# A change to a kernel

A Trainium2 kernel in Tile. Each change is traced through the code before it is run; then its result is given, and at the end why.

## The inputs

From the reference program:

~~~python
D_MODEL = 1024
BATCH = 1
SEQ = 256
DEPTH = 1
HEAD_DIM = 64
RWKV_HEADS = 12
RWKV_WIDTH = RWKV_HEADS * HEAD_DIM
DECAY_LORA = 64
ICLR_LORA = 64
GATE_LORA = 128
ATTN_GROUPS = ((128, 1), (512, 4), (2048, 16))
HEADS_PER_GROUP = 4
ATTN_HEADS = HEADS_PER_GROUP * len(ATTN_GROUPS)
ATTN_WIDTH = ATTN_HEADS * HEAD_DIM
ATTN_OUT_WIDTH = HEADS_PER_GROUP * HEAD_DIM
ATTN_BLOCK = 128
ROPE_THETA = 10000.0
D_FF = -(-8 * D_MODEL // (3 * 256)) * 256
SHIFT_WIDTH = 3 * RWKV_WIDTH + DECAY_LORA + ICLR_LORA + GATE_LORA
IN_WIDTH = SHIFT_WIDTH + 3 * ATTN_WIDTH + 2 * D_MODEL
NORM_EPS = 1e-6
GN_EPS = 64e-5
DEPTH_2 = 2
N_META = 16
BLOCK = 128
N_PAD = BLOCK - N_META
FOX_HEADS = 8
FOX_HEAD_DIM = D_MODEL // 16
FOX_WIDTH = FOX_HEADS * FOX_HEAD_DIM
GLA_HEADS = 4
GLA_WIDTH = D_MODEL // 2
GLA_DV = GLA_WIDTH // GLA_HEADS
GLA_DK = GLA_DV // 2
GLA_KWIDTH = GLA_HEADS * GLA_DK
GLA_GATE_RANK = 16
GLA_GATE_TEMP = 16.0
D_FF_2 = ((8 * D_MODEL // 3 + 127) // 128) * 128
def setup_inputs(seed=0):
    out = dict(first_inputs(seed))
    for name, value in second_inputs(seed + 1).items():
        if name != "x":
            out[name + "_2"] = value
    return out
def setup_inputs(seed=0):
    import zlib
    import numpy as np
    out = dict(_drawn_inputs(seed))
    spreads = {}
    factors = {'w2': 8.0,
     'lnx_b': 4.845,
     'g_gla_out_2': 11.777,
     'g_post_ffn1_2': 3.055,
     'g_pre_ffn2_2': 4.045,
     'g_post_ffn2_2': 5.836,
     'b_f_2': 46.968,
     'g_post_mix_2': 3.161}
    for name, (base, spread) in spreads.items():
        noise = np.random.default_rng([zlib.crc32(name.encode()), seed]).standard_normal(out[name].shape)
        drawn = base * np.exp(spread * noise) if base else spread * noise
        out[name] = __import__('jax').numpy.asarray(drawn.astype(out[name].dtype))
    for name, factor in factors.items():
        out[name] = (out[name] * factor).astype(out[name].dtype)
    return out
~~~

## The kernel

This version passes the check below. Parts that the changes do not touch are left out, as marked.

~~~python
import numpy as np
from contextlib import ExitStack
import concourse.bass as bass
import concourse.tile as tile
from concourse import mybir
from concourse.masks import make_identity
F32 = mybir.dt.float32
F32R = mybir.dt.float32r
AF = mybir.ActivationFunctionType
ALU = mybir.AluOpType
AX = mybir.AxisListType
PSUM = bass.MemoryType.PSUM
P = 128
D = 1024
KT = 8
DFF = 2816
FT = 22
EPS = 1e-6
NM = 16
class Net:
    def __init__(self, tc, I, O):
        self.tc, self.nc, self.I, self.O = tc, tc.nc, I, O
        self.n = 0
        self.set_, self.set_load, self.set_users = None, None, []
        self.bg = None
    def dbg(self, name, ap):
        pass
    def nm(self, s):
        self.n += 1
        return f"{s}_{self.n}"
    def setup(self, ctx):
        tc, nc = self.tc, self.nc
        self.cp = ctx.enter_context(tc.tile_pool(name="const", bufs=1))
        self.wp = ctx.enter_context(tc.tile_pool(name="wts", bufs=1))
        self.gp = ctx.enter_context(tc.tile_pool(name="glob", bufs=1))
        self.pp = ctx.enter_context(tc.tile_pool(name="ps", bufs=1, space=PSUM))
        self.ident = self.cp.tile([P, P], F32, name="ident")
        make_identity(nc, self.ident)
        self.ones = self.cp.tile([P, P], F32, name="ones")
        nc.vector.memset(self.ones, 1.0)
        self.h = self.cp.tile([P, KT, 272], F32, name="h")
        cv = self.cp.tile([P, 3], F32, name="cv")
        self.eps, self.pln2, self.gne = [cv[:, i:i + 1] for i in range(3)]
        for t_, v in ((self.eps, EPS), (self.pln2, float(10.0 * np.log(2.0))), (self.gne, 64e-5)):
            nc.vector.memset(t_, v)
    def ev(self, shape=(P, 272), dt=F32, tag="ev", bufs=8):
        return self.gp.tile(list(shape), dt, tag=tag, name=self.nm(tag), bufs=bufs)
    def big(self, shape, dt=F32):
        return self.sp.tile(list(shape), dt, tag="big", name=self.nm("big"), bufs=7)
    def xt(self, T):
        return self.gp.tile([P, KT, T], F32R, tag="x", name=self.nm("x"), bufs=2)
    def psmm(self, shape=(P, 512)):
        return self.pp.tile(list(shape), F32, tag="mm", name=self.nm("mm"), bufs=4)
    def psx(self, shape=(P, 512)):
        return self.pp.tile(list(shape), F32, tag="px", name=self.nm("px"), bufs=4)
    def wload(self, src, k, c):
        raw = self.wp.tile([P, k, c], F32, tag="raw", name=self.nm("raw"), bufs=3)
        self.nc.sync.dma_start(raw, src)
        return raw
    def wsplit(self, raw, k, c0, c=P):
        hi = self.wp.tile([P, k, c], F32R, tag="whi", name=self.nm("whi"), bufs=4)
        lo = self.wp.tile([P, k, c], F32R, tag="wlo", name=self.nm("wlo"), bufs=4)
        r = raw[:, :, c0:c0 + c]
        self.nc.scalar.activation(hi, r, AF.Copy)
        self.nc.vector.tensor_tensor(lo, r, hi.bitcast(F32), op=ALU.subtract)
        return hi, lo
    def wview(self, w, k0, k, c0, c):
        return w[k0 * P:(k0 + k) * P, c0:c0 + c].rearrange("(k p) n -> p k n", p=P)
    def mm3(self, ps, w, x, ks, first, last, kx0=0, t0=0, T=None):
        hi, lo = w
        n = len(ks)
        for i, k in enumerate(ks):
            xh, xl = x(kx0 + k)
            if T is not None:
                xh, xl = xh[:, t0:t0 + T], xl[:, t0:t0 + T]
            m = self.nc.tensor.matmul
            m(ps, hi[:, k, :], xh, start=first and i == 0, stop=False)
            m(ps, hi[:, k, :], xl, start=False, stop=False)
            m(ps, lo[:, k, :], xh, start=False, stop=last and i == n - 1)
    def load_x(self, x):
        nc = self.nc
        xt = self.gp.tile([P, 2, D], F32, tag="fgb", name="xtok", bufs=1)
        nc.sync.dma_start(xt, x.rearrange("(a p) d -> p a d", p=P))
        for k in range(KT):
            p_ = self.psx((P, 256))
            for a in range(2):
                nc.tensor.transpose(p_[:, a * P:(a + 1) * P], xt[:, a, k * P:(k + 1) * P], self.ident)
            nc.vector.tensor_copy(self.h[:, k, NM:], p_)
    def load_meta(self):
        nc = self.nc
        mt = self.wp.tile([16, D], F32, tag="raw", name="mt", bufs=3)
        nc.gpsimd.dma_start(mt, self.I["meta_tokens_2"])
        p_ = self.psx((P, P))
        for k in range(KT):
            nc.tensor.transpose(p_[:, k * 16:(k + 1) * 16], mt[:, k * P:(k + 1) * P], self.ident[:16, :16])
        nc.vector.tensor_copy(self.h[:, :, :NM], p_.rearrange("p (k t) -> p k t", k=KT))
    def proj(self, w, x, c0, n, T, t0, out):
        m = 0
        while m < n:
            c = min(2, n - m)
            raw = self.wload(self.wview(w, 0, KT, c0 + m * P, c * P), KT, c * P)
            for s in range(c):
                p_ = self.psmm((P, T))
                self.mm3(p_, self.wsplit(raw, KT, s * P), x, range(KT), True, True, t0=t0, T=T)
                out(m + s, p_)
            m += c
            if self.bg is not None:
                next(self.bg, None)
    def rstd(self, ss_ps, T, scale=1.0 / D, bias=None, out=None):
        nc = self.nc
        r = self.gp.tile([P, T], F32, tag="rstd", name=self.nm("rstd"), bufs=2) if out is None else out
        self.act(r, ss_ps, AF.Ln, bias=self.eps if bias is None else bias, scale=scale)
        self.act(r, r, AF.Exp, scale=-0.5)
        return r
    def act(self, out, in_, func, **kw):
        tc, nc = self.tc, self.nc
        name = {AF.Exp: "natural_log_exp_and_others", AF.Ln: "natural_log_exp_and_others",
                AF.Silu: "silu_and_others", AF.Sigmoid: "sigmoid_and_others"}.get(func)
        if name is None:
            assert func == AF.Tanh
            name = self.set_ if self.set_ in ("silu_and_others", "sigmoid_and_others") else "silu_and_others"
        dep = mybir.DependencyInfo(mybir.DependencyClass.NoSync, mybir.DependencyReason.DATA)
        if name != self.set_:
            ld = nc.scalar.preload_act_table_set(name).ins
            for i in self.set_users + ([self.set_load] if self.set_load is not None else []):
                tc.add_manual_dep(ld, i.name, dep, reason="table")
            self.set_, self.set_load, self.set_users = name, ld, []
        i = nc.scalar.activation(out, in_, func, **kw).ins
        tc.add_manual_dep(i, self.set_load.name, dep, reason="table")
        self.set_users.append(i)
    def prenorm(self, h, g, T):
        nc = self.nc
        xh, xl = self.xt(T), self.xt(T)
        acc = self.ev((P, T), tag="acc", bufs=2)
        for k in range(KT):
            self.prenorm_k(h, g, T, k, xh, xl, acc)
        return self.prenorm_end(xh, xl, acc, T)
    def to_next(self, g, h, T, f, row=None):
        nc = self.nc
        st = []
        def after(k):
            if k == 0:
                st.extend([self.xt(T + (2 if row is not None else 0)) for _ in range(2)])
                st.append(self.ev((P, T), tag="acc", bufs=2))
                if row is not None:
                    a, b = [t_[:, :, T:T + 1].rearrange("p k o -> p (k o)") for t_ in st[:2]]
                    nc.scalar.activation(a, row(), AF.Copy)
                    nc.vector.tensor_tensor(b, row(), a.bitcast(F32), op=ALU.subtract)
                    for t_ in st[:2]:
                        nc.gpsimd.memset(t_[:, :, T + 1:].bitcast(F32), 0.0)
            self.prenorm_k(h, g() if callable(g) else g, T, k, *st)
        f(after)
        return self.prenorm_end(*st, T)
    def prenorm_k(self, h, g, T, k, xh, xl, acc):
        nc = self.nc
        nc.scalar.activation(xh[:, k, :T], h[:, k, :], AF.Copy, scale=g[:, k:k + 1])
        nc.vector.scalar_tensor_tensor(xl[:, k, :T], h[:, k, :], g[:, k:k + 1], xh[:, k, :T].bitcast(F32),
                                       op0=ALU.mult, op1=ALU.subtract)
        if k == 0:
            nc.scalar.activation(acc, h[:, k, :], AF.Square)
        else:
            sq = self.ev((P, T))
            nc.scalar.activation(sq, h[:, k, :], AF.Square)
            nc.vector.tensor_add(acc, acc, sq)
    def prenorm_end(self, xh, xl, acc, T):
        ss = self.psx((P, T))
        self.nc.tensor.matmul(ss, self.ones, acc, start=True, stop=True)
        r = self.rstd(ss, T)
        return (lambda k: (xh[:, k, :], xl[:, k, :])), r
    def ffn(self, x, rstd, w_in, w_out, T, g_post, h, after, extra=0):
# ... lines 171 to 201 left out
    def proj_post(self, w, kgs, x, T, g, h, after):
        nc = self.nc
        fg = self.gp.tile([P, KT, T], F32, tag="fgb", name=self.nm("fgb"), bufs=1)
        acc = None
        ss = None
        for cp in range(4):
            raws = [self.wload(self.wview(w, k0, kn, cp * 256, 256), kn, 256) for k0, kn in kgs]
            for s in range(2):
                m = 2 * cp + s
                p_ = self.psmm((P, T))
                for raw, (k0, kn) in zip(raws, kgs):
                    self.mm3(p_, self.wsplit(raw, kn, s * P), x, range(kn), k0 == 0, k0 + kn == kgs[-1][0] + kgs[-1][1], kx0=k0)
                sq = self.ev((P, T), tag="acc", bufs=2) if m == 0 else self.ev((P, T))
                nc.scalar.activation(sq, p_, AF.Square)
                nc.scalar.activation(fg[:, m, :], p_, AF.Copy, scale=g[:, m:m + 1])
                if m == 0:
                    acc = sq
                elif m < KT - 1:
                    nc.vector.tensor_add(acc, acc, sq)
                else:
                    ss = self.psx((P, T))
                    nc.tensor.matmul(ss, self.ones, acc, start=True, stop=False)
                    nc.tensor.matmul(ss, self.ones, sq, start=False, stop=True)
        r = self.rstd(ss, T)
        for k in range(KT):
            t = self.ev((P, T))
            nc.vector.tensor_mul(t, fg[:, k, :], r)
            nc.vector.tensor_add(h[:, k, :], h[:, k, :], t)
            after(k)
    def merge(self, parts, T):
        nc = self.nc
        yh, yl = self.xt(T), self.xt(T)
        for cp in range(4):
            raws = [self.wload(self.wview(w, 0, kn, cp * 256, 256), kn, 256) for w, kn, _, _ in parts]
            for s in range(2):
                m = 2 * cp + s
                ys = []
                for raw, (_, kn, o, gate) in zip(raws, parts):
                    p_ = self.psmm((P, T))
                    self.mm3(p_, self.wsplit(raw, kn, s * P), o, range(kn), True, True)
                    y = self.ev((P, T))
                    nc.vector.scalar_tensor_tensor(y, gate[:, m, :], 1.0, p_, op0=ALU.add, op1=ALU.mult)
                    ys.append(y)
                nc.vector.tensor_add(ys[0], ys[0], ys[1])
                nc.scalar.activation(yh[:, m, :], ys[0], AF.Copy, scale=0.5)
                nc.vector.scalar_tensor_tensor(yl[:, m, :], ys[0], 0.5, yh[:, m, :].bitcast(F32),
                                               op0=ALU.mult, op1=ALU.subtract)
        return lambda k: (yh[:, k, :], yl[:, k, :])
RW = 768
NP = 6
E05 = float(np.exp(-0.5))
def consts1():
    c = {}
    f = np.arange(P)[:, None] % 64
# ... lines 256 to 278 left out
class Block1(Net):
    def start1(self, C):
        nc, cp, I = self.nc, self.cp, self.I
        T = 256
        rows = {}
        tiles = []
# ... lines 285 to 302 left out
        for pr, n in tiles:
            pt = self.psx((P, P))
            nc.tensor.transpose(pt[:, :n], pr[:n, :], self.ident[:n, :n])
            pc = cp.tile([P, n], F32, name=self.nm("pcol"))
# ... lines 307 to 309 left out
        self.sc = cp.tile([P, KT], F32, name="silu_c")
        self.act(self.sc, c1["c"], AF.Silu)
        self.mod = cp.tile([P, 48], F32, name="mod")
        h = self.h[:, :, NM:]
        self.h1 = h
        for _ in self.modulation([0, 4, 1, 5, 2, 6, 3, 7]):
# ... lines 316 to 325 left out
        xn = self.gp.tile([P, KT, T], F32, tag="fgb", name=self.nm("xn"), bufs=1)
        for k in range(KT):
            nc.vector.tensor_mul(xn[:, k, :], h[:, k, :], r)
        g1 = cp.tile([P, KT], F32, name="g1")
        nc.vector.scalar_tensor_tensor(g1, self.mod[:, 8:16], 1.0, c1["g_pre_mix"], op0=ALU.add, op1=ALU.mult)
        xh, xl = self.xt(T), self.xt(T)
        for k in range(KT):
            nc.vector.tensor_scalar(xn[:, k, :], xn[:, k, :], g1[:, k:k + 1], self.mod[:, k:k + 1], op0=ALU.mult, op1=ALU.add)
            nc.scalar.activation(xh[:, k, :], xn[:, k, :], AF.Copy)
            nc.vector.tensor_tensor(xl[:, k, :], xn[:, k, :], xh[:, k, :].bitcast(F32), op=ALU.subtract)
        self.dbg("h", xh.bitcast(F32))
        return lambda k: (xh[:, k, :], xl[:, k, :])
    def modulation(self, cols):
        nc = self.nc
        for c in cols:
            raw = self.wload(self.wview(self.I["w_ada"][0], 0, KT, c * 256, 256), KT, 256)
            ps = self.psmm((P, 256))
            for k in range(KT):
                g = 32 * (k % 4)
                nc.tensor.matmul(ps[g:g + 32, :], self.sc[:, k:k + 1].to_broadcast([P, 32]), raw[:, k, :],
                                 start=k < 4, stop=k >= 4, tile_position=(0, g))
            row = self.ev((P, 256))
            nc.vector.tensor_copy(row, ps)
            pt = self.psmm((P, 2, P))
            for j in range(2):
                nc.tensor.transpose(pt[:, j, :], row[:, j * P:(j + 1) * P], self.ident)
            m = self.mod[:, 2 * c:2 * c + 2]
            nc.vector.tensor_reduce(m, pt[:, :, 0:P:32], axis=AX.X, op=ALU.add)
            nc.vector.tensor_add(m, m, self.c1["b_ada"][:, 2 * c:2 * c + 2])
            yield
    def s3(self, shape=(P, 3, 256), dt=F32):
        return self.mp.tile(list(shape), dt, tag="s3", name=self.nm("s3"), bufs=18)
    def q4(self):
        return self.mp.tile([P, 1056], F32, tag="q4", name=self.nm("q4"), bufs=3)
    def e1(self, shape=(P, 256)):
        return self.mp.tile(list(shape), F32, tag="e1", name=self.nm("e1"), bufs=4)
    def g8(self, n=KT):
        return self.mp.tile([P, n, 256], F32, tag="g8", name=self.nm("g8"), bufs=2)
    def mixer1(self, x, C, ctx_pool, after):
        nc, I = self.nc, self.I
        T = 256
        self.mp = mp = ctx_pool.enter_context(self.tc.tile_pool(name="mix1", bufs=1))
        w = I["w_in"][0]
        one = mp.tile([P, 3 * 256 + 3 * 128 + 5 * 64 + 2 * 32], F32, name="one")
# ... lines 370 to 375 left out
        self.k1 = k
        dilr = self.s3((P, 768))
        nc.gpsimd.dma_start(dilr, C["dil"])
        self.dil = mp.tile([P, 768], F32R, name="dil")
        nc.vector.tensor_copy(self.dil, dilr)
        self.identr1 = mp.tile([P, P], F32R, name="identr1")
        nc.vector.tensor_copy(self.identr1, self.ident)
        lora = self.s3((P, RW))
        nc.gpsimd.dma_start(lora[0:64], I["w2"][0])
        nc.gpsimd.dma_start(lora[64:128], I["a2"][0])
        c1 = self.c1
        omu = mp.tile([P, 20], F32, name="omu")
        nc.vector.tensor_scalar(omu, c1["mu_shift"], -1.0, 1.0, op0=ALU.mult, op1=ALU.add)
        oka = mp.tile([P, 6], F32, name="oka")
        nc.vector.tensor_scalar(oka, c1["k_a"], -1.0, 1.0, op0=ALU.mult, op1=ALU.add)
        def shifted(m, p_, out):
            nc.scalar.activation(out, p_, AF.Copy, scale=omu[:, m:m + 1])
            nc.vector.scalar_tensor_tensor(out[:, 1:], p_[:, :T - 1], c1["mu_shift"][:, m:m + 1], out[:, 1:],
                                           op0=ALU.mult, op1=ALU.add)
        lw = mp.tile([P, 2, T], F32, name="lw")
        self.proj(w, x, 2304, 2, T, 0, lambda m, p_: shifted(18 + m, p_, lw[:, m, :]))
        self.act(lw[0:64, 0, :], lw[0:64, 0, :], AF.Tanh)
        self.act(lw[:, 1, :], lw[:, 1, :], AF.Sigmoid)
        sa = [[self.s3(), self.s3()] for _ in range(2)]
        for i, b in enumerate(("w0", "a0")):
            r = slice(64 * i, 64 * i + 64)
            for p in range(NP):
                z = self.psx((P, T))
                nc.tensor.matmul(z, lora[r, p * P:(p + 1) * P], lw[r, 0, :], start=True, stop=True)
                self.act(sa[p // 3][i][:, p % 3, :], z, AF.Sigmoid, bias=c1[b][:, p:p + 1])
        ys = []
        for hf in range(2):
            sg, aa = sa[hf]
            ops = [self.s3() for _ in range(4)]
            pv, bon = self.s3(), self.s3()
            pc = mp.tile([P, 3, 4], F32, tag="pc", name=self.nm("pc"), bufs=2)
            for p0, n in ((0, 2), (2, 1)):
                pk, pr = {}, {}
                for base, store in ((6, pk), (0, pr), (12, None)):
                    def out(m, p_):
                        t_ = pv[:, p0 + m, :] if store is None else self.e1()
                        shifted(base + 3 * hf + p0 + m, p_, t_)
                        if store is not None:
                            store[p0 + m] = t_
                    self.proj(w, x, (base + 3 * hf + p0) * P, n, T, 0, out)
                for p in range(p0, p0 + n):
                    self.rwkv_prep(p, 3 * hf + p, pk[p], pr[p], pv, sg, aa, *ops, bon, pc, oka)
            ys.append((self.rwkv_chain(*ops, pv, pc, C), bon))
        z = self.rwkv_out(ys, lw[:, 1, :])
        self.bg = self.modulation(range(8, 24))
        ga, gb = self.g8(), self.g8()
        gate = lambda dst, c0: self.proj(w, x, c0, 8, T, 0, lambda m, p_: nc.scalar.activation(dst[:, m, :], p_, AF.Copy))
        gate(ga, 4864)
        aq, ak = [[self.s3(), self.s3()] for _ in range(2)]
        for dst, c0, sc in ((aq, 2560, 0.125), (ak, 3328, 1.0)):
            def out(m, p_):
                q = self.ev((P, T))
                nc.scalar.activation(q, p_, AF.Copy, scale=sc)
                rp = self.psmm((P, T))
                nc.tensor.matmul(rp, k["rot"], q, start=True, stop=True)
                t_ = self.ev((P, T))
                nc.vector.tensor_mul(t_, rp, k["sin"])
                d = dst[m // 3][:, m % 3, :]
                nc.vector.tensor_mul(d, q, k["cos"])
                nc.vector.tensor_add(d, d, t_)
            self.proj(w, x, c0, 6, T, 0, out)
        av = [self.s3((P, RW)) for _ in range(2)]
        vf = [self.ev((P, T)) for _ in range(6)]
        self.proj(w, x, 4096, 6, T, 0, lambda m, p_: nc.scalar.activation(vf[m], p_, AF.Copy))
        for a in range(2):
            for m0, m1 in ((0, 4), (4, 6)):
                p_ = self.psmm()
                for m in range(m0, m1):
                    nc.tensor.transpose(p_[:, (m - m0) * P:(m - m0 + 1) * P], vf[m][:, a * P:(a + 1) * P], self.ident)
                nc.scalar.activation(av[a][:, m0 * P:m1 * P], p_[:, :(m1 - m0) * P], AF.Copy)
        ao = self.dilated(aq, ak, av)
        gate(gb, 5888)
        for _ in self.bg:
            pass
        self.bg = None
        self.dbg("z", self.zz[0][0].bitcast(F32))
        self.dbg("z1", self.zz[1][0].bitcast(F32))
        for m in (ga, gb):
            for kk in range(KT):
                self.act(m[:, kk, :], m[:, kk, :], AF.Tanh, scale=0.5)
        yx = self.merge([(I["w_a"][0], 6, z, ga), (I["w_b"][0], 2, ao, gb)], T)
        cp = self.cp
        gm = cp.tile([P, 3, KT], F32, name="gm")
        mod = self.mod
        nc.vector.tensor_mul(gm[:, 0, :], c1["g_post_mix"], mod[:, 16:24])
        nc.vector.scalar_tensor_tensor(gm[:, 1, :], mod[:, 32:40], 1.0, c1["g_pre_ffn"], op0=ALU.add, op1=ALU.mult)
        nc.vector.tensor_mul(gm[:, 2, :], c1["g_post_ffn"], mod[:, 40:48])
        self.gm = gm
        self.proj_post(I["w_out"][0], [(0, 8)], yx, T, gm[:, 0, :], self.h1, after)
    def rwkv_prep(self, p, pa, pk, pr, pv, sg, aa, kt_, rt_, bt_, kkt, bon, pc, oka):
        nc, c1, k1 = self.nc, self.c1, self.k1
        T = 256
        col = lambda n: c1[n][:, pa:pa + 1]
        cs, cm = self.ev((P, T)), self.ev((P, T))
        nc.vector.tensor_tensor_scan(cs, k1["rst"], sg[:, p, :], 0.0, op0=ALU.mult, op1=ALU.add)
        nc.vector.tensor_sub(cm, cs, sg[:, p, :])
        ep, em = self.ev((P, T)), self.ev((P, T))
        self.act(ep, cs, AF.Exp, scale=-E05)
        self.act(cm, cm, AF.Exp, scale=-E05)
        self.act(em, cs, AF.Exp, scale=E05)
        nc.vector.tensor_copy(pc[:, p, :], ep[:, 63::64])
        nc.vector.tensor_mul(rt_[:, p, :], pr, ep)
        sq = self.ev((P, T))
        nc.scalar.activation(sq, pk, AF.Square, scale=col("k_k"))
        ss = self.psmm((P, T))
        nc.tensor.matmul(ss, k1["bo"], sq, start=True, stop=True)
        nc.vector.tensor_scalar_max(sq, ss, 1e-24)
        self.act(sq, sq, AF.Ln, scale=float(2.0 ** 20))
        self.act(sq, sq, AF.Exp, scale=-0.5, bias=self.pln2)
        nc.vector.scalar_tensor_tensor(sq, pk, col("k_k"), sq, op0=ALU.mult, op1=ALU.mult)
        nc.vector.tensor_mul(kt_[:, p, :], sq, cm)
        nc.vector.tensor_mul(sq, sq, aa[:, p, :])
        nc.vector.tensor_mul(bt_[:, p, :], sq, em)
        k2 = self.ev((P, T))
        nc.vector.tensor_scalar(k2, aa[:, p, :], col("k_a"), oka[:, pa:pa + 1], op0=ALU.mult, op1=ALU.add)
        nc.vector.tensor_mul(k2, k2, pk)
        nc.vector.tensor_mul(kkt[:, p, :], k2, em)
        nc.vector.scalar_tensor_tensor(k2, pr, col("r_k"), k2, op0=ALU.mult, op1=ALU.mult)
        bs = self.psmm((P, T))
        nc.tensor.matmul(bs, k1["bo"], k2, start=True, stop=True)
        nc.vector.tensor_mul(bon[:, p, :], bs, pv[:, p, :])
    def rwkv_chain(self, kt_, rt_, bt_, kkt, pv, pc, C):
        nc, k1, mp = self.nc, self.k1, self.mp
        NB, NH, NP = 12, 6, 3
        rows = [slice(0, 64), slice(64, 128)]
        blk = lambda t_, h, b: t_[rows[h], b // 4, (b % 4) * 64:(b % 4) * 64 + 64]
        bc = lambda m, n: m.unsqueeze(1).to_broadcast([P, n, m.shape[1]])
        mm = nc.tensor.matmul
        an = self.s3((P, NB, 64))
        a32 = self.q4()[:, :1024].rearrange("p (a b) -> p a b", a=32)
        nc.gpsimd.memset(a32[:, NB:, :], 0.0)
        for b0 in range(0, NB, NH):
            ps = self.psx((P, NH, 64))
            for b in range(NH):
                for h in range(2):
                    mm(ps[rows[h], b, :], blk(kt_, h, b0 + b), blk(bt_, h, b0 + b), start=True, stop=True)
            nc.vector.tensor_tensor(an[:, b0:b0 + NH, :], ps, bc(k1["mA"], NH), op=ALU.mult)
        q32 = [slice(32 * q, 32 * q + 32) for q in range(4)]
        for q in range(4):
            o = 32 * (q % 2)
            nc.scalar.activation(a32[q32[q], :NB, :], an[q32[q], :, o:o + 32], AF.Copy)
        l = self.q4()
        nc.vector.transpose(l[:, :1024], a32.rearrange("p a b -> p b a"))
# ... lines 524 to 533 left out
        xa, xt = [self.q4()[:, :1024].rearrange("p (b j) -> p b j", b=32) for i in range(2)]
# ... lines 535 to 537 left out
        g32 = self.mp.tile([P, NB, 32], F32, tag="g32", name=self.nm("g32"), bufs=1)
# ... lines 539 to 543 left out
        for b0 in range(0, NB, NH):
# ... lines 545 to 552 left out
            for b in range(b0, b0 + NH):
                for i, (lh, rh) in enumerate(((g32, xa), (xa, g32))):
                    for q in range(4):
                        mm(ps[q32[q], i, b - b0, :], lh[q32[q], b, :], rh[q32[q], b, :], start=True, stop=True,
                           tile_position=(32 * q, 32 * q))
            for i in range(2):
                for q in range(4):
                    o = 32 * (q % 2)
                    nc.scalar.activation(x64[i][q32[q], b0:b0 + NH, o:o + 32], ps[q32[q], i], AF.Copy)
        g64 = self.s3((P, NB, 64))
        nc.gpsimd.tensor_copy(g64, bc(k1["eye64"], NB))
        tt = self.s3((P, NB, 64))
        for b0 in range(0, NB, NH):
            ps = self.psx((P, NH, 64))
# ... lines 567 to 569 left out
            nc.vector.copy_predicated(g64[:, b0:b0 + NH, :], bc(k1["m32"].bitcast(u32), NH), ps)
            ps = self.psx((P, NH, 64))
            for b in range(b0, b0 + NH):
                for h in range(2):
                    mm(ps[rows[h], b - b0, :], x64[0][rows[h], b, :], g64[rows[h], b, :], start=True, stop=True)
            nc.scalar.activation(tt[:, b0:b0 + NH, :], ps, AF.Copy)
        y = self.s3()
        S = None
        H2 = [(p, h) for p in range(NP) for h in range(2)]
        for c in range(4):
            B = lambda t_, p, h: blk(t_, h, 4 * p + c)
            tok = self.s3((P, 4, NP, 64))
            kv = self.s3((P, 4, NP, 64))
            akt, bbt, bkt, btok = [tok[:, i] for i in range(4)]
            ktok, vtok, R, U = [kv[:, i] for i in range(4)]
            for dst, lh, rh, m in ((akt, kkt, kt_, "mK"), (bbt, bt_, rt_, "mB"), (bkt, kkt, rt_, "mB")):
                ps = self.psx((P, NP, 64))
                for p, h in H2:
                    mm(ps[rows[h], p, :], B(lh, p, h), B(rh, p, h), start=True, stop=True)
                nc.vector.tensor_tensor(dst, ps, bc(k1[m], NP), op=ALU.mult)
            for dst, src in ((vtok, pv), (btok, bt_), (ktok, kkt)):
                ps = self.psx((P, NP, 64))
                for p, h in H2:
                    mm(ps[rows[h], p, :], B(src, p, h), self.ident[rows[h], rows[h]], start=True, stop=True)
                nc.scalar.activation(dst, ps, AF.Copy)
            ps = self.psx((P, NP, 64))
            for p, h in H2:
# ... lines 597 to 604 left out
            if c < 3:
                ps = self.psx((P, NP, 64))
                for p, h in H2:
                    mm(ps[rows[h], p, :], ktok[rows[h], p, :], vtok[rows[h], p, :], start=True, stop=False)
                    mm(ps[rows[h], p, :], btok[rows[h], p, :], U[rows[h], p, :], start=False, stop=True)
                S2 = mp.tile([P, NP, 64], F32, tag="S", name=self.nm("S"), bufs=2)
                if c:
                    nc.vector.tensor_add(S2, S, ps)
                    src = S2
                else:
                    src = ps
                nc.vector.tensor_tensor(S2, src, pc[:, :, c:c + 1].to_broadcast([P, NP, 64]), op=ALU.mult)
            ps = self.psx((P, NP, 64))
            for p, h in H2:
                mm(ps[rows[h], p, :], vtok[rows[h], p, :], bkt[rows[h], p, :], start=True, stop=False)
                if c:
                    mm(ps[rows[h], p, :], S[rows[h], p, :], B(rt_, p, h), start=False, stop=False)
                mm(ps[rows[h], p, :], U[rows[h], p, :], bbt[rows[h], p, :], start=False, stop=True)
            nc.scalar.activation(y[:, :, c * 64:(c + 1) * 64], ps, AF.Copy)
            if c < 3:
                S = S2
        return y
    def rwkv_out(self, ys, sgate):
        nc, c1, k1 = self.nc, self.c1, self.k1
        T = 256
        g2 = self.s3((P, RW))
        nc.gpsimd.dma_start(g2, self.I["g2"][0])
        zz = [(self.s3((P, 3, T), F32R), self.s3((P, 3, T), F32R)) for _ in range(2)]
        self.zz = zz
        for p in range(NP):
            y, bon = ys[p // 3]
            zh, zl = zz[p // 3]
            q = p % 3
            col = lambda n: c1[n][:, p:p + 1]
            d = self.psx((P, T))
            nc.tensor.matmul(d, k1["cen"], y[:, q, :], start=True, stop=True)
            sq = self.ev((P, T))
            nc.scalar.activation(sq, d, AF.Square)
            ss = self.psx((P, T))
            nc.tensor.matmul(ss, k1["bo"], sq, start=True, stop=True)
            r = self.ev((P, T))
            self.rstd(ss, T, scale=1.0 / 64.0, bias=self.gne, out=r)
            nc.vector.tensor_mul(r, r, d)
            nc.vector.tensor_scalar(r, r, col("lnx_w"), col("lnx_b"), op0=ALU.mult, op1=ALU.add)
            nc.vector.tensor_add(r, r, bon[:, q, :])
            g = self.psx((P, T))
            nc.tensor.matmul(g, g2[:, p * P:(p + 1) * P], sgate, start=True, stop=True)
            nc.vector.tensor_mul(r, r, g)
            nc.scalar.activation(zh[:, q, :], r, AF.Copy)
            nc.vector.tensor_tensor(zl[:, q, :], r, zh[:, q, :].bitcast(F32), op=ALU.subtract)
        return lambda k: (zz[k // 3][0][:, k % 3, :], zz[k // 3][1][:, k % 3, :])
    def dilated(self, aq, ak, av):
        nc = self.nc
        rows = [slice(0, 64), slice(64, 128)]
        ao = [self.s3((P, 2, 256), F32R) for _ in range(2)]
        self.ao = ao
        mm = nc.tensor.matmul
        o = None
        for s in range(4):
            r = rows[s % 2]
            m = lambda g: 2 * g + s // 2
            A, B, Cc = self.psx(), self.psx(), self.psx()
            for t_, c0, g, q, n, mc in ((A, 0, 0, 1, 256, 0), (A, 256, 1, 1, 256, 256), (B, 0, 2, 1, 256, 512),
                                        (Cc, 0, 0, 0, 128, 128), (Cc, 128, 1, 0, 128, 384), (Cc, 256, 2, 0, 128, 640)):
                mm(t_[:, c0:c0 + n], aq[m(g) // 3][r, m(g) % 3, q * P:(q + 1) * P], ak[m(g) // 3][r, m(g) % 3, :n], start=True, stop=False)
                mm(t_[:, c0:c0 + n], self.identr1, self.dil[:, mc:mc + n], start=False, stop=True)
            st = self.mp.tile([P, 10], F32, tag="dst", name=self.nm("dst"), bufs=2)
            nc.vector.tensor_reduce(st[:, 0:1], A, axis=AX.X, op=ALU.max, negate=True)
            nc.vector.tensor_reduce(st[:, 1:2], B[:, :256], axis=AX.X, op=ALU.max, negate=True)
            nc.vector.tensor_reduce(st[:, 2:3], Cc[:, :384], axis=AX.X, op=ALU.max, negate=True)
            nc.vector.tensor_tensor(st[:, 0:1], st[:, 0:1], st[:, 1:2], op=ALU.min)
            pr, pr0 = self.s3((P, 768)), self.s3((P, 384))
            for i, (t_, b, n, dst) in enumerate(((A, 0, 512, pr[:, :512]), (B, 0, 256, pr[:, 512:]), (Cc, 2, 384, pr0))):
                self.act(dst, t_[:, :n], AF.Exp, bias=st[:, b:b + 1], accum_out=st[:, 3 + i:4 + i])
            nc.vector.tensor_add(st[:, 6:7], st[:, 3:4], st[:, 4:5])
            nc.vector.tensor_copy(st[:, 7:8], st[:, 5:6])
            nc.vector.reciprocal(st[:, 8:10], st[:, 6:8])
            nc.vector.tensor_scalar_mul(pr, pr, st[:, 8:9])
            nc.vector.tensor_scalar_mul(pr0, pr0, st[:, 9:10])
            if s % 2 == 0:
                o = self.psx((P, 256))
            for g in range(3):
                pt = self.psx((P, 384))
                nc.tensor.transpose(pt[:, 0:128], pr0[:, g * P:(g + 1) * P], self.ident)
                nc.tensor.transpose(pt[:, 128:256], pr[:, g * 256:g * 256 + P], self.ident)
                nc.tensor.transpose(pt[:, 256:384], pr[:, g * 256 + P:(g + 1) * 256], self.ident)
                pts = self.s3((P, 384))
                if g == 1:
                    nc.vector.tensor_copy(pts, pt)
                else:
                    nc.scalar.activation(pts, pt, AF.Copy)
                c = slice((4 * g + s) * 64, (4 * g + s) * 64 + 64)
                mm(o[r, :], av[0][:, c], pts[:, 0:256], start=g == 0, stop=False, skip_group_check=True)
                mm(o[r, P:], av[1][:, c], pts[:, 256:384], start=False, stop=g == 2, skip_group_check=True)
            if s % 2:
                nc.scalar.activation(ao[0][:, s // 2, :], o, AF.Copy)
                nc.vector.tensor_tensor(ao[1][:, s // 2, :], o, ao[0][:, s // 2, :].bitcast(F32), op=ALU.subtract)
        return lambda k: (ao[0][:, k, :], ao[1][:, k, :])
# ... lines 703 to 710 left out
    mm = np.zeros((P, 16))
# ... lines 712 to 722 left out
class Block2(Net):
    def setup2(self, ctx, C):
        nc, I = self.nc, self.I
        T = 272
        self.sp = cp = ctx.enter_context(self.tc.tile_pool(name="work", bufs=1))
        msk = self.gt((P, 416))
        nc.gpsimd.dma_start(msk, C["foxmask"])
        self.foxmask = cp.tile([P, 416], F32R, name="foxmask")
        nc.vector.tensor_copy(self.foxmask, msk)
        self.ident_r = cp.tile([P, P], F32R, name="ident_r")
        nc.vector.tensor_copy(self.ident_r, self.ident)
        self.foxmeta = cp.tile([P, 16], F32, name="foxmeta")
        nc.gpsimd.dma_start(self.foxmeta, C["foxmeta"])
        self.sel = cp.tile([P, 8], F32, name="sel")
        nc.gpsimd.dma_start(self.sel, C["sel"])
        self.glamask = cp.tile([P, 5, P], F32, name="glamask")
# ... lines 739 to 751 left out
        self.pcol = cp.tile([P, n], F32, name="pcol2")
        nc.vector.tensor_copy(self.pcol, pt[:, :n])
        self.col = {k: self.pcol[:, a:a + m] for k, (a, m) in self.col.items()}
        for w in ("g_post_ffn1_2", "g_post_ffn2_2"):
            for l in range(2):
                g = cp.tile([P, KT], F32, name=f"{w}_{l}h")
                nc.vector.tensor_scalar_mul(g, self.col[w, l], 0.5)
                self.col[w, l] = g
        self.bf = cp.tile([P, 2], F32, name="bf")
# ... lines 761 to 763 left out
        self.wal = cp.tile([P, 2, 256], F32, name="wal")
        nc.gpsimd.dma_start(self.wal[32:48], I["w_alpha_up_2"].rearrange("l r n -> r l n"))
    def block2(self, x, r):
        T = 272
        h, c = self.h, self.col
        for l in range(2):
            I = self.I
# ... lines 771 to 784 left out
    def tok_major(self, vf, vt, vm):
        nc = self.nc
        for a in range(3):
            p_ = self.psx()
            n = 16 if a == 2 else P
            lo = 0 if a == 2 else 16 + a * P
            for k in range(4):
                nc.tensor.transpose(p_[:n, k * P:(k + 1) * P], vf[k][:, lo:lo + n], self.ident)
            nc.scalar.activation(vm if a == 2 else vt[:, a, :], p_[:n], AF.Copy)
    def mixer(self, x, rstd, l, q0, hq, after):
        nc, sp = self.nc, self.sp
        T = 272
        Tq = T - q0
        rq = rstd[:, q0:]
        w = self.I["w_in_2"][l]
        rawz = self.wp.tile([P, KT, P], F32, tag="raw", name=self.nm("raw"), bufs=3)
# ... lines 801 to 803 left out
        p_ = self.psmm((P, T))
        self.mm3(p_, self.wsplit(rawz, KT, 0), x, range(KT), True, True)
        fg = sp.tile([P, T], F32, tag="fg", name=self.nm("fg"), bufs=1)
        nc.vector.tensor_mul(fg, p_, rstd)
        ncum = sp.tile([P, T], F32, tag="ncum", name=self.nm("ncum"), bufs=1)
# ... lines 809 to 826 left out
        for nmv, c0 in (("gv", 2056), ("fv", 1024)):
# ... lines 828 to 830 left out
            m_ = sp.tile([16, 512], F32, tag=nmv + "m", name=self.nm(nmv), bufs=1)
# ... lines 832 to 841 left out
        gr = sp.tile([P, 4, Tq], F32, tag="gr", name=self.nm("gr"), bufs=1)
        self.proj(w, x, 2584, 4, Tq, q0, lambda m, p_: nc.vector.tensor_mul(gr[:, m, :], p_, rq))
        ma, mb = self.big([P, KT, Tq]), self.big([P, KT, Tq])
        of = self.fox(fq, fk, vt["fv"], ncum, q0)
        self.proj(w, x, 3096, 8, Tq, q0, lambda m, p_: nc.vector.tensor_mul(ma[:, m, :], p_, rq))
        self.proj(w, x, 4120, 8, Tq, q0, lambda m, p_: nc.vector.tensor_mul(mb[:, m, :], p_, rq))
        self.dbg(f"fox{l}", of.bitcast(F32))
        self.dbg(f"att{l}", att[0][0]); self.dbg(f"atb{l}", att[0][1]); self.dbg(f"at0{l}", att[1][0])
        rg, oraw = self.gla_out(att, vt["gv"], q0)
        self.act(gr, gr, AF.Silu)
        og = self.big([P, 8, Tq], F32R)
        for h in range(4):
            nc.vector.tensor_mul(oraw[h], oraw[h], rg[h])
            nc.vector.scalar_tensor_tensor(oraw[h], oraw[h], self.col["g_gla_out_2", l][:, h:h + 1], gr[:, h, :],
                                           op0=ALU.mult, op1=ALU.mult)
            nc.scalar.activation(og[:, h, :], oraw[h], AF.Copy)
            nc.vector.tensor_tensor(og[:, 4 + h, :], oraw[h], og[:, h, :].bitcast(F32), op=ALU.subtract)
        self.dbg(f"gla{l}", og.bitcast(F32))
        for m in (ma, mb):
            for k in range(KT):
                self.act(m[:, k, :], m[:, k, :], AF.Tanh, scale=0.5)
        y = self.merge([(w_, 4, (lambda k, o=o: (o[:, k, :], o[:, 4 + k, :])), g_) for w_, o, g_ in
                        ((self.I["w_fox_o_2"][l], of, ma), (self.I["w_gla_o_2"][l], og, mb))], Tq)
        self.proj_post(self.I["w_out_2"][l], [(0, 8)], y, Tq,
                       self.col["g_post_mix_2", l], hq, after)
    def logsig(self, z, bias, n, T, shape):
        nc = self.nc
        zb = self.gt(shape)
        a = self.gt(shape)
        for p in range(n):
            src, d = (z[p], zb[:, p]) if n > 1 else (z, zb)
            nc.scalar.activation(d, src, AF.Identity, bias=bias[p])
        nc.scalar.activation(a, zb, AF.Abs)
        self.act(a, a, AF.Exp, scale=-1.0)
        self.act(a, a, AF.Ln, bias=1.0)
        nc.vector.scalar_tensor_tensor(zb, zb, 0.0, a, op0=ALU.min, op1=ALU.subtract)
        return zb
    def gt(self, shape, dt=F32):
        return self.sp.tile(list(shape), dt, tag="gt", name=self.nm("gt"), bufs=4)
    def gla_att(self, gq, gk, cb, q0):
        nc, sp = self.nc, self.sp
        T = 272
        S = 1.0 / 16.0
        a4 = self.big([P, 8 * T])
        att = [a4[:, e * 768:(e + 1) * 768].rearrange("p (a b c) -> p a b c", a=2, b=3) for e in range(2)]
        at0 = [a4[:16, 1536:1536 + 2 * T].rearrange("p (a t) -> p a t", a=2),
               sp.tile([16, 2, T], F32, tag="at01", name=self.nm("at01"), bufs=1)]
# ... lines 889 to 908 left out
        def mm(out, e, kh, qh, p, s0, sn, t0, tn):
            nc.tensor.matmul(out, kh[rows[e], p, s0:s0 + sn], qh[rows[e], p, t0:t0 + tn], start=True, stop=True)
# ... lines 911 to 913 left out
        def blocks(ps, qh, kh, i):
            for e in range(2):
                for p in range(2):
                    for a in range(2):
                        b = NM + a * P
                        mm(ps[e][:, p, a, :], e, kh, qh, p, b, P, b, P)
                    if meta:
                        mm(meta[e][:, p, i, :], e, kh, qh, p, 0, 16, 0, 16)
        def merge(ps, i):
            for e in range(2):
                dst = att[e][:, :, 0:3:2, :]
                msk = self.glamask[:, i, :].unsqueeze(1).unsqueeze(1)
                if i == 0:
                    nc.vector.tensor_tensor(dst, ps[e], msk.to_broadcast([P, 2, 2, P]), op=ALU.mult)
                else:
                    nc.vector.copy_predicated(dst, msk.bitcast(mybir.dt.uint32).to_broadcast([P, 2, 2, P]), ps[e])
        qh, kh = level(128, False)
        ps = [self.psx((P, 2, P)) for e in range(2)]
# ... lines 932 to 947 left out
        ps = [self.psx((P, 2, 2, P)) for e in range(2)]
# ... lines 949 to 975 left out
    def gla_out(self, att, v, q0):
        nc = self.nc
        T = 272
        Tq = T - q0
        at, at0 = att
# ... lines 981 to 999 left out
    def fox(self, fq, fk, v, ncum, q0):
        nc, sp = self.nc, self.sp
        T = 272
        vt, vm = v
        of = self.big([P, 8, T - q0], F32R)
        pm = sp.tile([16, 8, 16], F32, tag="pm", name=self.nm("pm"), bufs=1)
        rows = [slice(0, 64), slice(64, 128)]
        sel = lambda h, n: self.sel[rows[h % 2], h:h + 1].to_broadcast([64, n])
        if not q0:
            ps = [self.psx((16, 4, 16)) for e in range(2)]
            sm = sp.tile([16, 4, 2, 16], F32, tag="sm", name=self.nm("sm"), bufs=1)
# ... lines 1011 to 1017 left out
            mx = sp.tile([16, 8], F32, tag="smx", name=self.nm("smx"), bufs=2)
# ... lines 1019 to 1021 left out
            mx = sp.tile([16, 8], F32, tag="smx", name=self.nm("smx"), bufs=2)
# ... lines 1023 to 1029 left out
        for p in range(4):
            o = self.psx((P, T))
            for e in range(2):
# ... lines 1033 to 1040 left out
                st = sp.tile([P, 6], F32, tag="st", name=self.nm("st"), bufs=3)
# ... lines 1042 to 1068 left out
class Kernel(Block1, Block2):
    def run(self, ctx, C, out):
        nc, I = self.nc, self.I
        T = 256
# ... lines 1073 to 1090 left out
_INS = """x c w_ada b_ada g_pre_mix g_post_mix w_in mu_shift w0 w2 a0 a2 g2 k_k k_a r_k lnx_w lnx_b w_a w_b w_out
# ... lines 1092 to 1094 left out
def kernel(**inputs):
# ... lines 1096 to 1098 left out
    arrays, I, C = {}, {}, {}
# ... lines 1100 to 1103 left out
    for name, a in arrays.items():
        ap = nc.dram_tensor(name, a.shape, mybir.dt.from_np(a.dtype), kind="ExternalInput").ap()
# ... lines 1106 to 1109 left out
    out = nc.dram_tensor("out_0", (256, D), F32, kind="ExternalOutput").ap()
# ... lines 1111 to 1116 left out
~~~

## The check

Each version is built for the chip and then run in the instruction-level simulator with its race detector on. The run must end, and the outputs must be finite and agree with the reference within bounds. A version can fail by a data race, a semaphore race, a deadlock, NaN or inf, wrong values, a read of memory that it has not written, or a refusal by the build. The simulator fills memory that was never written with NaN and refuses most reads of bytes that still belong to an earlier tile. Tile gives a tile its slot at its first write; tiles of one tag take their slots in the order in which the code first writes them, while other ready work may be reordered; a deadlock over slots is found when the kernel is built.

## Change 1, to the kernel above

~~~diff
--- before.py
+++ after.py
@@ -23,6 +23,8 @@
         self.n = 0
         self.set_, self.set_load, self.set_users = None, None, []
         self.bg = None
+        self.behind = None
+        self.nosync = mybir.DependencyInfo(mybir.DependencyClass.NoSync, mybir.DependencyReason.DATA)
     def dbg(self, name, ap):
         pass
     def nm(self, s):
@@ -74,7 +76,9 @@
             if T is not None:
                 xh, xl = xh[:, t0:t0 + T], xl[:, t0:t0 + T]
             m = self.nc.tensor.matmul
-            m(ps, hi[:, k, :], xh, start=first and i == 0, stop=False)
+            f = m(ps, hi[:, k, :], xh, start=first and i == 0, stop=False).ins
+            if i == 0 and self.behind is not None:
+                self.tc.add_manual_dep(f, self.behind.name, self.nosync, reason="order")
             m(ps, hi[:, k, :], xl, start=False, stop=False)
             m(ps, lo[:, k, :], xh, start=False, stop=last and i == n - 1)
     def load_x(self, x):
@@ -119,14 +123,13 @@
         if name is None:
             assert func == AF.Tanh
             name = self.set_ if self.set_ in ("silu_and_others", "sigmoid_and_others") else "silu_and_others"
-        dep = mybir.DependencyInfo(mybir.DependencyClass.NoSync, mybir.DependencyReason.DATA)
         if name != self.set_:
             ld = nc.scalar.preload_act_table_set(name).ins
             for i in self.set_users + ([self.set_load] if self.set_load is not None else []):
-                tc.add_manual_dep(ld, i.name, dep, reason="table")
+                tc.add_manual_dep(ld, i.name, self.nosync, reason="table")
             self.set_, self.set_load, self.set_users = name, ld, []
         i = nc.scalar.activation(out, in_, func, **kw).ins
-        tc.add_manual_dep(i, self.set_load.name, dep, reason="table")
+        tc.add_manual_dep(i, self.set_load.name, self.nosync, reason="table")
         self.set_users.append(i)
     def prenorm(self, h, g, T):
         nc = self.nc
@@ -228,25 +231,26 @@
             nc.vector.tensor_mul(t, fg[:, k, :], r)
             nc.vector.tensor_add(h[:, k, :], h[:, k, :], t)
             after(k)
-    def merge(self, parts, T):
-        nc = self.nc
-        yh, yl = self.xt(T), self.xt(T)
+    def merge(self, parts, T, gates, tiles):
+        nc = self.nc
+        yh, yl = tiles
         for cp in range(4):
-            raws = [self.wload(self.wview(w, 0, kn, cp * 256, 256), kn, 256) for w, kn, _, _ in parts]
+            gt = gates(cp)
+            raws = [self.wload(self.wview(w, 0, kn, cp * 256, 256), kn, 256) for w, kn, _ in parts]
             for s in range(2):
                 m = 2 * cp + s
                 ys = []
-                for raw, (_, kn, o, gate) in zip(raws, parts):
+                for raw, (_, kn, o), gate in zip(raws, parts, gt):
                     p_ = self.psmm((P, T))
                     self.mm3(p_, self.wsplit(raw, kn, s * P), o, range(kn), True, True)
                     y = self.ev((P, T))
-                    nc.vector.scalar_tensor_tensor(y, gate[:, m, :], 1.0, p_, op0=ALU.add, op1=ALU.mult)
+                    nc.vector.scalar_tensor_tensor(y, gate[s], 1.0, p_, op0=ALU.add, op1=ALU.mult)
                     ys.append(y)
                 nc.vector.tensor_add(ys[0], ys[0], ys[1])
-                nc.scalar.activation(yh[:, m, :], ys[0], AF.Copy, scale=0.5)
-                nc.vector.scalar_tensor_tensor(yl[:, m, :], ys[0], 0.5, yh[:, m, :].bitcast(F32),
+                nc.scalar.activation(yh(m), ys[0], AF.Copy, scale=0.5)
+                nc.vector.scalar_tensor_tensor(yl(m), ys[0], 0.5, yh(m).bitcast(F32),
                                                op0=ALU.mult, op1=ALU.subtract)
-        return lambda k: (yh[:, k, :], yl[:, k, :])
+        return lambda k: (yh(k), yl(k))
 RW = 768
 NP = 6
 E05 = float(np.exp(-0.5))
@@ -354,13 +358,11 @@
             nc.vector.tensor_add(m, m, self.c1["b_ada"][:, 2 * c:2 * c + 2])
             yield
     def s3(self, shape=(P, 3, 256), dt=F32):
-        return self.mp.tile(list(shape), dt, tag="s3", name=self.nm("s3"), bufs=18)
+        return self.mp.tile(list(shape), dt, tag="s3", name=self.nm("s3"), bufs=23)
     def q4(self):
         return self.mp.tile([P, 1056], F32, tag="q4", name=self.nm("q4"), bufs=3)
     def e1(self, shape=(P, 256)):
         return self.mp.tile(list(shape), F32, tag="e1", name=self.nm("e1"), bufs=4)
-    def g8(self, n=KT):
-        return self.mp.tile([P, n, 256], F32, tag="g8", name=self.nm("g8"), bufs=2)
     def mixer1(self, x, C, ctx_pool, after):
         nc, I = self.nc, self.I
         T = 256
@@ -404,7 +406,10 @@
                 nc.tensor.matmul(z, lora[r, p * P:(p + 1) * P], lw[r, 0, :], start=True, stop=True)
                 self.act(sa[p // 3][i][:, p % 3, :], z, AF.Sigmoid, bias=c1[b][:, p:p + 1])
         ys = []
+        yy = self.gp.tile([P, 2 * RW], F32, tag="fgb", name="yy", bufs=1)
         for hf in range(2):
+            if hf:
+                self.bg = self.modulation(range(8, 24))
             sg, aa = sa[hf]
             ops = [self.s3() for _ in range(4)]
             pv, bon = self.s3(), self.s3()
@@ -420,12 +425,9 @@
                     self.proj(w, x, (base + 3 * hf + p0) * P, n, T, 0, out)
                 for p in range(p0, p0 + n):
                     self.rwkv_prep(p, 3 * hf + p, pk[p], pr[p], pv, sg, aa, *ops, bon, pc, oka)
-            ys.append((self.rwkv_chain(*ops, pv, pc, C), bon))
-        z = self.rwkv_out(ys, lw[:, 1, :])
-        self.bg = self.modulation(range(8, 24))
-        ga, gb = self.g8(), self.g8()
-        gate = lambda dst, c0: self.proj(w, x, c0, 8, T, 0, lambda m, p_: nc.scalar.activation(dst[:, m, :], p_, AF.Copy))
-        gate(ga, 4864)
+            y = yy[:, hf * RW:(hf + 1) * RW].rearrange("p (a t) -> p a t", a=3)
+            self.rwkv_chain(*ops, pv, pc, C, y)
+            ys.append((y, bon))
         aq, ak = [[self.s3(), self.s3()] for _ in range(2)]
         for dst, c0, sc in ((aq, 2560, 0.125), (ak, 3328, 1.0)):
             def out(m, p_):
@@ -448,17 +450,28 @@
                 for m in range(m0, m1):
                     nc.tensor.transpose(p_[:, (m - m0) * P:(m - m0 + 1) * P], vf[m][:, a * P:(a + 1) * P], self.ident)
                 nc.scalar.activation(av[a][:, m0 * P:m1 * P], p_[:, :(m1 - m0) * P], AF.Copy)
-        ao = self.dilated(aq, ak, av)
-        gate(gb, 5888)
         for _ in self.bg:
             pass
         self.bg = None
+        z = self.rwkv_out(ys, lw[:, 1, :])
+        ao = self.dilated(aq, ak, av)
         self.dbg("z", self.zz[0][0].bitcast(F32))
         self.dbg("z1", self.zz[1][0].bitcast(F32))
-        for m in (ga, gb):
-            for kk in range(KT):
-                self.act(m[:, kk, :], m[:, kk, :], AF.Tanh, scale=0.5)
-        yx = self.merge([(I["w_a"][0], 6, z, ga), (I["w_b"][0], 2, ao, gb)], T)
+        def gates(cp):
+            r = [[], []]
+            if cp == 0:
+                self.behind = self.set_users[-1]
+            for i, c0 in enumerate((4864, 5888)):
+                def out(m, p_):
+                    g = self.ev((P, T))
+                    self.act(g, p_, AF.Tanh, scale=0.5)
+                    r[i].append(g)
+                self.proj(w, x, c0 + cp * 256, 2, T, 0, out)
+            self.behind = None
+            return r
+        ys = [[self.s3(dt=F32R) for _ in range(3)] for _ in range(2)]
+        ys = [lambda m, t_=t_: t_[m // 3][:, m % 3, :] for t_ in ys]
+        yx = self.merge([(I["w_a"][0], 6, z), (I["w_b"][0], 2, ao)], T, gates, ys)
         cp = self.cp
         gm = cp.tile([P, 3, KT], F32, name="gm")
         mod = self.mod
@@ -499,7 +512,7 @@
         bs = self.psmm((P, T))
         nc.tensor.matmul(bs, k1["bo"], k2, start=True, stop=True)
         nc.vector.tensor_mul(bon[:, p, :], bs, pv[:, p, :])
-    def rwkv_chain(self, kt_, rt_, bt_, kkt, pv, pc, C):
+    def rwkv_chain(self, kt_, rt_, bt_, kkt, pv, pc, C, y):
         nc, k1, mp = self.nc, self.k1, self.mp
         NB, NH, NP = 12, 6, 3
         rows = [slice(0, 64), slice(64, 128)]
@@ -573,7 +586,6 @@
                 for h in range(2):
                     mm(ps[rows[h], b - b0, :], x64[0][rows[h], b, :], g64[rows[h], b, :], start=True, stop=True)
             nc.scalar.activation(tt[:, b0:b0 + NH, :], ps, AF.Copy)
-        y = self.s3()
         S = None
         H2 = [(p, h) for p in range(NP) for h in range(2)]
         for c in range(4):
@@ -623,7 +635,6 @@
             nc.scalar.activation(y[:, :, c * 64:(c + 1) * 64], ps, AF.Copy)
             if c < 3:
                 S = S2
-        return y
     def rwkv_out(self, ys, sgate):
         nc, c1, k1 = self.nc, self.c1, self.k1
         T = 256
@@ -860,8 +871,11 @@
         for m in (ma, mb):
             for k in range(KT):
                 self.act(m[:, k, :], m[:, k, :], AF.Tanh, scale=0.5)
-        y = self.merge([(w_, 4, (lambda k, o=o: (o[:, k, :], o[:, 4 + k, :])), g_) for w_, o, g_ in
-                        ((self.I["w_fox_o_2"][l], of, ma), (self.I["w_gla_o_2"][l], og, mb))], Tq)
+        ys = [self.xt(Tq) for _ in range(2)]
+        y = self.merge([(w_, 4, (lambda k, o=o: (o[:, k, :], o[:, 4 + k, :]))) for w_, o in
+                        ((self.I["w_fox_o_2"][l], of), (self.I["w_gla_o_2"][l], og))], Tq,
+                       lambda cp: [[g[:, 2 * cp + s, :] for s in range(2)] for g in (ma, mb)],
+                       [lambda m, t_=t_: t_[:, m, :] for t_ in ys])
         self.proj_post(self.I["w_out_2"][l], [(0, 8)], y, Tq,
                        self.col["g_post_mix_2", l], hq, after)
     def logsig(self, z, bias, n, T, shape):
~~~

### Trace

1. Hunks in order.
- `__init__`: adds `behind`, `nosync`.
- `mm3`: optional NoSync edge from the group's first matmul to `self.behind`.
- `act`: reuses `self.nosync`.
- `merge`: outputs come from `tiles`; gates come from `gates(cp)`; tags ev, mm, raw, whi, wlo.
- `s3`: bufs 18 to 23; `g8` removed.
- `mixer1`: `yy`, [P, 1536] F32, tag fgb, bufs 1; `modulation(range(8, 24))` starts at hf=1.
- `rwkv_chain` writes the passed `y`, a view of `yy`; early gate projections removed.
- `bg` drained before `rwkv_out` and `dilated`; gates projected inside `merge` into ev tiles; six F32R s3 output tiles.
- `mixer` (block 2): passes two `xt` tiles and gate views.

2. Space. An s3 slot is 3×256×4 = 3072 B; five more add 15360 B. `g8` was 2×8×256×4 = 16384 B. Pool mix1 shrinks by 1024 B. `yy` is 6144 B, under the existing fgb tile [P, 8, 256] of 8192 B, so glob does not grow.

3. fgb slot: can `yy` block or be blocked? First-write order is xtok, `xn`, `yy`, `fg`. The last read of `xn` is the `xl` subtraction in `start1`, which precedes all of the mixer. The last read of `yy` is `matmul(d, k1["cen"], y[:, q, :])` in `rwkv_out` at p=5. `fg` is first written in `proj_post`, from `yx`, which depends on `z`. The chain runs forward only. `y[:, :, c*64:(c+1)*64]` for c=0..3 fills 3×256 = 768 columns per half, so both halves are fully written before the read.

4. Tag x, bufs 2. `x` is now read until the cp=3 gate projection, so merge outputs in x slots would deadlock. They go to s3: `ys = [[self.s3(dt=F32R) for _ in range(3)] ...]`. `t_[m // 3][:, m % 3, :]` gives m=0 → tile 0 row 0, m=5 → tile 1 row 2, m=7 → tile 2 row 1. Tile 2 row 2 is never written and `proj_post` reads k=0..7 only. The next `xt` pair is taken in `after(0)`, once every reader of `x` has finished. The dtype F32R matches the old `xt` tiles.

5. s3 live count. In `merge`: zz 4, ao 2, outputs 6 = 12. In `dilated`: aq/ak 4, av 2, zz 4, ao 2, plus pr, pr0, pts = 15 and a few in flight. In `rwkv_out`: bon 2, g2, zz 4, aq/ak/av 6 = 13. During the hf=1 chain, printed tiles: ops 4, pv, bon 2, an, g64, tt, tok, kv, two `x64`, about 14; the attention tiles add six and come after the chain's tiles in first-write order. All counts are under 23. Lines 524 to 604 of `rwkv_chain` are partly left out.

6. ev ring (bufs 8) in `merge` at cp=0. Order: ga0, ga1, gb0, gb1 (4 slots), then s=0: ya, yb (6 slots). `scalar_tensor_tensor(y, gate[s], ...)` frees ga0 and gb0. At s=1 two more bring the allocations to 8. yb frees after `tensor_add`, ya after the `yl(m)` write. At cp=1 the four new gates need slots freed by cp=0 readers, and those readers depend only on earlier tiles. Peak need is 6, so no cycle forms; cp=3 repeats the pattern.

7. ev ring with `bg` still running in the attention projections. Each `proj` loop trip calls `next(self.bg)`. For hf=1 there are 3 trips at (0,2) and 3 at (2,1): columns 8..13. aq takes 3 trips (14..16), ak 3 (17..19), v 3 (20..22), and the drain takes 23. In the v projection `vf[0..5]` hold six ev slots until the transposes. First-write order is vf0, vf1, row(20), vf2, vf3, row(21), vf4, vf5, row(22). Each `row` is freed after its two transposes into `pt`, which need an mm slot. The projection's mm tiles before it are evacuated into vf tiles that already have slots, and `ps` into `row` itself. Peak is 6 + 1, with a slot to spare. row(22) needs only row(20) or row(21) released, and neither depends on later work.

8. `modulation` inside hf=1. `row` is written between the projections and `rwkv_prep`; it dies at once. `rwkv_prep` holds cs, cm, ep, em, sq, k2 = 6 ev tiles, and `pk`, `pr` sit in e1. `self.mod[:, 16:48]` is written for c=8..23 before `gm` reads it. `self.bg` is not None at the drain, because `if hf:` sets it. `modulation` uses no `self.act`, so table order is untouched.

9. Gate values. Old: copy to `ga[:, m]` from column 4864 + 128m, then Tanh with scale 0.5. New: column `c0 + cp * 256`, n=2, and `r[i]` gets s=0, 1, so the column is c0 + 128(2cp+s) = c0 + 128m. At cp=3, s=1, c0=5888: columns 6784..6912, and IN_WIDTH = 2560+2304+2048 = 6912. In bounds. `zip(raws, parts, gt)` pairs `z` with 4864 and `ao` with 5888, as `ga`, `gb` were. ScalarE reads PSUM and writes SBUF; the Trainium skill page "PSUM — Partial Sum Buffer" lists ScalarE as a PSUM reader. `x` is already normalised in `start1`, so no rstd factor is lost.

10. Does the manual edge close a cycle? At cp=0 `self.set_users[-1]` is the last `act` traced: the third Exp of `dilated` at s=3. In `act`, `tc.add_manual_dep(i, self.set_load.name, ...)` makes the first argument follow the named one, so the gate matmuls follow that Exp. That Exp needs A, B, Cc from the px ring, aq/ak, and s3 slots for pr, pr0. None of these depends on a gate matmul. The gate tiles in tags mm, raw, whi, wlo and ev come later in first-write order than everything `dilated` and `rwkv_out` use, and `dilated` uses none of mm, raw or ev. The edge points back in trace order. It joins two engines as NoSync; it carries no data, so no access depends on it. How the builder treats such an edge is not printed.

11. Table order. The first Tanh switches to `silu_and_others`; its load follows all Exp/Ln users, including those of `rwkv_out` and `dilated`. Gate PSUM tiles in mm (bufs 4) cannot be evacuated before then. Could they starve an earlier Exp user of an mm slot? Earlier mm tiles (`ss`, `bs` in `rwkv_prep`, v transposes, modulation 23) precede them in first-write order, and `rwkv_out` uses px. The next switch, in `rstd` of `proj_post`, follows all 16 Tanh, and it depends on `merge` anyway.

12. raw ring (bufs 3) in `merge`. Per cp: two gate raws, each freed after its two `wsplit`s, then two part raws held together: peak need 2. whi/wlo tiles are read by the `mm3` that follows, whi also by the subtraction in `wsplit` that makes wlo.

13. Block 2. `gates(cp)[i][s]` is `g[:, 2*cp+s, :]`, equal to the old `gate[:, m, :]` for ma, mb. The `t_=t_` default binds each tile separately. `self.behind` is reset to None at the end of `gates`, so no stray edge reaches later `mm3` calls.

14. Weighing. No certain fault was found. The riskiest places are the six held `vf` tiles with `row` interleaved in the 8-slot ev ring, closed by `row` being released after its transposes, and the new cross-engine edge, closed by `self.behind = self.set_users[-1]` naming an instruction earlier in the trace. A slot deadlock or a build refusal remains possible but is not shown. The forecast is a pass.

Verdict before the run: it passes the check (chance of passing: 77 in 100).

### Result

The version passed the check.

## Why change 1 passed

A near version deadlocked:

~~~text
DeadlockException: Deadlock detected!
Tile x_667_4023 (needed by I-4197, InstActivation from kernel.py::250) is waiting for a slot of tag 'x' of pool 'glob' (bufs=2); all of that tag's slots are held by x_61_330, x_62_331.
Tile ev_764_4609 (needed by I-4610, InstTensorScalarPtr from kernel.py::247) is waiting for a slot of tag 'ev' of pool 'glob' (bufs=8); all of that tag's slots are held by ev_692_4181, ev_700_4222, ev_728_4395, ev_736_4436, ev_745_4485, ev_749_4516, ev_754_4549, ev_758_4580.
[cut]
~~~

From that version to this one:

~~~diff
--- before.py
+++ after.py
@@ -232,7 +232,7 @@
             nc.vector.tensor_add(h[:, k, :], h[:, k, :], t)
             after(k)
-    def merge(self, parts, T, gates):
-        nc = self.nc
-        yh, yl = self.xt(T), self.xt(T)
+    def merge(self, parts, T, gates, tiles):
+        nc = self.nc
+        yh, yl = tiles
         for cp in range(4):
             gt = gates(cp)
@@ -248,8 +248,8 @@
                     ys.append(y)
                 nc.vector.tensor_add(ys[0], ys[0], ys[1])
-                nc.scalar.activation(yh[:, m, :], ys[0], AF.Copy, scale=0.5)
-                nc.vector.scalar_tensor_tensor(yl[:, m, :], ys[0], 0.5, yh[:, m, :].bitcast(F32),
+                nc.scalar.activation(yh(m), ys[0], AF.Copy, scale=0.5)
+                nc.vector.scalar_tensor_tensor(yl(m), ys[0], 0.5, yh(m).bitcast(F32),
                                                op0=ALU.mult, op1=ALU.subtract)
-        return lambda k: (yh[:, k, :], yl[:, k, :])
+        return lambda k: (yh(k), yl(k))
 RW = 768
 NP = 6
@@ -470,5 +470,7 @@
             self.behind = None
             return r
-        yx = self.merge([(I["w_a"][0], 6, z), (I["w_b"][0], 2, ao)], T, gates)
+        ys = [[self.s3(dt=F32R) for _ in range(3)] for _ in range(2)]
+        ys = [lambda m, t_=t_: t_[m // 3][:, m % 3, :] for t_ in ys]
+        yx = self.merge([(I["w_a"][0], 6, z), (I["w_b"][0], 2, ao)], T, gates, ys)
         cp = self.cp
         gm = cp.tile([P, 3, KT], F32, name="gm")
@@ -870,7 +872,9 @@
             for k in range(KT):
                 self.act(m[:, k, :], m[:, k, :], AF.Tanh, scale=0.5)
+        ys = [self.xt(Tq) for _ in range(2)]
         y = self.merge([(w_, 4, (lambda k, o=o: (o[:, k, :], o[:, 4 + k, :]))) for w_, o in
                         ((self.I["w_fox_o_2"][l], of), (self.I["w_gla_o_2"][l], og))], Tq,
-                       lambda cp: [[g[:, 2 * cp + s, :] for s in range(2)] for g in (ma, mb)])
+                       lambda cp: [[g[:, 2 * cp + s, :] for s in range(2)] for g in (ma, mb)],
+                       [lambda m, t_=t_: t_[:, m, :] for t_ in ys])
         self.proj_post(self.I["w_out_2"][l], [(0, 8)], y, Tq,
                        self.col["g_post_mix_2", l], hq, after)
~~~

The riskiest place is the tag x of pool glob, `tag="x", ... bufs=2`. Both slots hold `xh, xl` from `start1`. The kernel before the change finished `gate(ga, 4864)` and `gate(gb, 5888)` before `merge`, so the pair was dead when `merge` took `self.xt(T), self.xt(T)`. The change moves the gate projections into `merge`: `gt = gates(cp)` reads `x` on every trip up to cp=3.

The rule comes from Tile's slot allocation: a tile gets its slot at its first write, and the holder keeps it until its last reader is done. The passing version takes the outputs from another tag: `ys = [[self.s3(dt=F32R) for _ in range(3)] for _ in range(2)]`, passed in as `yh, yl = tiles`.

The near version kept `yh, yl = self.xt(T), self.xt(T)`. Its message shows x_667_4023, needed by the activation I-4197, waiting while x_61_330 and x_62_331, the `start1` pair (no printed line takes an x tile between `start1` and `merge`), hold both slots. That activation, at line 250, is the write of `yh[:, m, :]`, which reads `ys[0]`. Every m leaves one `ys[0]` ev tile unread, so the four of m=0..3 and the four gates of cp=2 fill the ring of 8, and ev_764_4609 (I-4610, line 247), the first `y` of m=4, waits. The four mm tiles of m=4 and m=5 are then never read out, the cp=3 projections get no mm slot and never read `x`, and the cycle closes. The deadlock was found at build, so no program resulted. Behaviour on a chip: not run.

The trace in hindsight. Step 4 decided it: `x` is read until cp=3, so with the ev ring of 8 the outputs could not stay in tag x with bufs=2; the near version's message confirms this.

In step 7, at "Peak is 6 + 1, with a slot to spare": even if row(21) and row(22) were both live with six `vf` tiles, 8 of 8, no cycle would follow. Step 5 adds up at "about 14" (4+1+2+1+1+1+1+1+2 = 14), but that the two `x64` are s3 tiles rests on left-out lines.

Step 10 left open how the builder treats the cross-engine NoSync edge; the pass settles that it builds without a cycle.

To carry over. When a change moves the readers of an input tile into a later loop, list what that loop first writes under the same tag and check that `bufs` covers the old tiles and the new ones together.
